# A change to a kernel

A Trainium2 kernel in Tile. Each change is traced through the code before it is run; then its result is given, and at the end why.

## The inputs

From the reference program:

~~~python
D_MODEL = 1024
BATCH = 1
SEQ = 256
DEPTH = 1
HEAD_DIM = 64
CONV_WIDTH = D_MODEL // 4
RET_WIDTH = D_MODEL // 4
ATT_WIDTH = D_MODEL // 2
MIX_WIDTH = CONV_WIDTH + RET_WIDTH + ATT_WIDTH
RET_HEADS = RET_WIDTH // HEAD_DIM
ATT_HEADS = ATT_WIDTH // HEAD_DIM
CONV_K = 31
RET_CHUNK = 128
MOBA_BLOCK = 256
MOBA_TOPK = 3
Q_CHUNK = 32
RMS_EPS = 1e-6
LN_EPS = 1e-5
NEG = -1e30
IN_SIZES = (CONV_WIDTH, CONV_WIDTH, CONV_WIDTH,
            RET_WIDTH, RET_WIDTH, RET_WIDTH, RET_WIDTH,
            ATT_WIDTH, ATT_WIDTH, ATT_WIDTH, ATT_WIDTH)
IN_WIDTH = sum(IN_SIZES)
SPLIT_POINTS = tuple(int(s) for s in np.cumsum(IN_SIZES)[:-1])
kernel_name = "hymba_conv_retention_moba_hybrid"
_drawn_inputs = setup_inputs
def setup_inputs(seed: int = 0) -> dict:
    key = jax.random.key(seed)
    ks = jax.random.split(key, 12)
    f32 = jnp.float32
    x = jax.random.normal(ks[0], (BATCH, SEQ, D_MODEL), f32)
    norm_g = 1.0 + 0.05 * jax.random.normal(ks[1], (DEPTH, D_MODEL), f32)
    w_in = jax.random.normal(ks[2], (DEPTH, D_MODEL, IN_WIDTH), f32) * D_MODEL ** -0.5
    conv_w = jax.random.normal(ks[3], (DEPTH, CONV_K, CONV_WIDTH), f32) * CONV_K ** -0.5
    conv_b = 0.02 * jax.random.normal(ks[4], (DEPTH, CONV_WIDTH), f32)
    conv_ln_g = 1.0 + 0.05 * jax.random.normal(ks[5], (DEPTH, CONV_WIDTH), f32)
    conv_ln_b = 0.02 * jax.random.normal(ks[6], (DEPTH, CONV_WIDTH), f32)
    conv_pw_w = jax.random.normal(ks[7], (DEPTH, CONV_WIDTH, CONV_WIDTH), f32) * CONV_WIDTH ** -0.5
    conv_pw_b = 0.02 * jax.random.normal(ks[8], (DEPTH, CONV_WIDTH), f32)
    w_out = jax.random.normal(ks[9], (DEPTH, MIX_WIDTH, D_MODEL), f32) * MIX_WIDTH ** -0.5
    final_g = 1.0 + 0.05 * jax.random.normal(ks[10], (D_MODEL,), f32)
    return {"x": x, "norm_g": norm_g, "w_in": w_in, "conv_w": conv_w, "conv_b": conv_b,
            "conv_ln_g": conv_ln_g, "conv_ln_b": conv_ln_b, "conv_pw_w": conv_pw_w,
            "conv_pw_b": conv_pw_b, "w_out": w_out, "final_g": final_g}
def setup_inputs(seed=0):
    import zlib
    import numpy as np
    out = dict(_drawn_inputs(seed))
    spreads = {}
    factors = {'conv_b': 8.0, 'conv_ln_g': 5.448, 'conv_ln_b': 8.0, 'conv_pw_b': 8.0}
    for name, (base, spread) in spreads.items():
        noise = np.random.default_rng([zlib.crc32(name.encode()), seed]).standard_normal(out[name].shape)
        drawn = base * np.exp(spread * noise) if base else spread * noise
        out[name] = __import__('jax').numpy.asarray(drawn.astype(out[name].dtype))
    for name, factor in factors.items():
        out[name] = (out[name] * factor).astype(out[name].dtype)
    return out
~~~

## The kernel

This version passes the check below.

~~~python
from contextlib import ExitStack
import numpy as np
import concourse.bass as bass
import concourse.tile as tile
from concourse import mybir
from concourse.masks import make_identity
from concourse._compat import with_exitstack
F32 = mybir.dt.float32
BF16 = mybir.dt.bfloat16
F32R = mybir.dt.float32r
AF = mybir.ActivationFunctionType
ALU = mybir.AluOpType
PSUM = bass.MemoryType.PSUM
P = 128
SEQ = 256
D = 1024
KC = D // P
HD = 64
TAPS = 31
RET_HEADS = 4
ATT_HEADS = 8
GW = 512
WARM = 7
RAW, PARTS = 7, 8
WIDE = SEQ + 1024
SPLIT_AHEAD, LOAD_AHEAD = 4, 6
ON_DVE = set(range(13))
A_VAL, A_GLU, A_GATE, R_Q, R_K, R_V, R_GATE, M_Q, M_K, M_V, M_GATE = (
    0, 256, 512, 768, 1024, 1280, 1536, 1792, 2304, 2816, 3328)
FIRST = [(A_VAL, P), (A_GLU, P), (A_VAL + P, P), (A_GLU + P, P), (R_V, 256), (R_GATE, 256)]
STEPS = ["rq0", "rk0", "rq1", "rk1", "ag0", "ag1"] + [f"mv{i}" for i in range(4)] + \
    [f"mg{i}" for i in range(4)] + ["mq0", "pw"] + [f"{a}{i}" for i in range(4) for a in ("mq", "mk")][1:]
SLOT = {"rq": R_Q, "rk": R_K, "ag": A_GATE, "mg": M_GATE, "mq": M_Q, "mk": M_K}
ROW = {"mv": M_V}
CH = 32
LAST = 256
FILL = {"rq0": 4, "rk0": 5, "rq1": 4, "rk1": 4, "ag0": 4, "ag1": 5, "mv0": 5, "mv1": 5, "mv2": 5, "mv3": 5, "mg0": 5,
        "mg1": 5, "mg2": 6}
@with_exitstack
def hybrid(ctx: ExitStack, tc: tile.TileContext, x0, xw, xn, wi, wo, taps, pw, fg, dec, bias, out):
    nc = tc.nc
    const = ctx.enter_context(tc.tile_pool(name="const", bufs=1))
    rawp = ctx.enter_context(tc.tile_pool(name="rawp", bufs=RAW))
    hlp = ctx.enter_context(tc.tile_pool(name="hlp", bufs=PARTS))
    work = ctx.enter_context(tc.tile_pool(name="work", bufs=2))
    psum = ctx.enter_context(tc.tile_pool(name="psum", bufs=6, space=PSUM))
    accp = ctx.enter_context(tc.tile_pool(name="accp", bufs=2, space=PSUM))
    ctx.enter_context(tc.manual_schedule())
    def bank(name):
        return psum.tile([P, 512], F32, name=name, tag="ps")
    def side(name):
        return accp.tile([P, 512], F32, name=name, tag="acc")
    w_of = lambda n: nc.const_aps.tensor(1.0, [P, n], BF16)
    p_warm = side("p_warm")
    for _ in range(WARM):
        nc.tensor.matmul(p_warm, w_of(P), w_of(512), start=True, stop=True)
    nc.tensor.matmul(p_warm[:, :256], w_of(P), w_of(256), start=True, stop=True)
    tiny = const.tile([P, 2], F32, name="tiny")
    nc.gpsimd.memset(tiny, 0.0)
    nc.scalar.activation(tiny[:, 1:2], tiny[:, 0:1], AF.Sigmoid)
    mhalf = const.tile([P, 8], F32, name="mhalf")
    nc.gpsimd.memset(mhalf, -0.5)
    ident = const.tile([P, P], F32, name="ident")
    make_identity(nc, ident)
    u = const.tile([P, 2, TAPS - 1 + SEQ], F32, name="u")
    nc.gpsimd.memset(u[:, :, :TAPS - 1], 0.0)
    units = []
    CUTS = [(-SEQ, 256, 512, 1024)] + [(-SEQ, 512, 1024)] * 2 + [(-SEQ, 1024)] * (KC - 3)
    for k in range(KC):
        for a, b in zip(CUTS[k], CUTS[k][1:]):
            units.append((xw[k], SEQ + a, b - a, f"g{k}_{max(a, 0)}"))
    ROWS = len(units)
    at_step, off = {}, 0
    for name in STEPS:
        at_step[name] = len(units)
        if name == "pw":
            units.append((pw, 0, 512, name))
        else:
            units.append((wi, off, 2 * GW, name))
            off += 2 * GW
    WO = len(units)
    units += [(wo, h * KC * GW + 2 * i * GW, 2 * GW, f"o{h}_{i}") for i in range(4) for h in range(2)]
    raws, parts, raw_x = {}, {}, {}
    def load(j):
        src, off, n, name = units[j]
        raws[j] = rawp.tile([P, WIDE], F32, name="raw_" + name, tag="raw")[:, :n]
        nc.sync.dma_start(out=raws[j], in_=src[:, off:off + n])
        if name[0] == "g" and name.endswith("_0"):
            k = int(name[1])
            raw_x[k], raws[j] = raws[j][:, :SEQ], raws[j][:, SEQ:]
    def high(j):
        n, name = raws[j].shape[1], units[j][3]
        hi = hlp.tile([P, 1024], F32R, name="hi_" + name, tag="hi")[:, :n]
        lo = hlp.tile([P, 1024], F32R, name="lo_" + name, tag="lo")[:, :n]
        nc.scalar.copy(out=hi, in_=raws[j])
        parts[j] = hi, lo
    def low(j):
        hi, lo = parts[j]
        eng = nc.vector if j in ON_DVE else nc.gpsimd
        eng.tensor_tensor(out=lo, in0=raws.pop(j), in1=hi.bitcast(F32), op=ALU.subtract)
    at = {"load": 0, "split": 0}
    def ahead(j):
        while at["load"] < min(len(units), j + LOAD_AHEAD + 1) or at["split"] < min(len(units), j + SPLIT_AHEAD + 1):
            if at["split"] < min(at["load"], j + SPLIT_AHEAD + 1) and at["load"] - at["split"] >= RAW - 1 or \
                    at["load"] >= min(len(units), j + LOAD_AHEAD + 1):
                high(at["split"])
                low(at["split"])
                at["split"] += 1
            else:
                load(at["load"])
                extra.get(at["load"], lambda: None)()
                at["load"] += 1
    first_sb = const.tile([P, CH + SEQ + 256], F32, name="first_sb", tag="xt_dec")
    xh = const.tile([P, KC, SEQ], F32R, name="xh")
    xl = const.tile([P, KC, SEQ], F32R, name="xl")
    xn_sb = const.tile([P, 2, D], F32, name="xn_sb")
    ch = const.tile([P, CH], F32, name="ch")
    cb = [ch[:, 8 + c:9 + c] for c in range(2)]
    lng = [ch[:, 10 + c:11 + c] for c in range(2)]
    lnb = [ch[:, 12 + c:13 + c] for c in range(2)]
    pwb = [ch[:, 14 + c:15 + c] for c in range(2)]
    tp = const.tile([P, 2, TAPS], F32, name="tp")
    dec_sb = const.tile([P, RET_HEADS, 384], F32, name="dec_sb", tag="xt_dec")
    bias_sb = {0: const.tile([P, 4, 384], F32, name="bias0")}
    fg_sb = const.tile([P, D], F32, name="fg_sb")
    def load_fg():
        nc.sync.dma_start(out=fg_sb, in_=bass.AP(tensor=fg.tensor, offset=fg.offset, ap=[[0, P], [1, D]]))
    def load_bias(i):
        if i:
            bias_sb[i] = const.tile([P, 4, 384], F32, name="bias1", tag="xt_dec")
        nc.sync.dma_start(out=bias_sb[i], in_=bias[:, 4 * i:4 * i + 4])
    extra = {ROWS + 1: lambda: nc.sync.dma_start(out=tp, in_=taps),
             ROWS + 3: lambda: nc.sync.dma_start(out=dec_sb, in_=dec),
             ROWS + 9: lambda: load_bias(0),
             ROWS + 13: lambda: load_bias(1),
             WO + 7: load_fg}
    def x_chunk(k):
        src, g = raw_x.pop(k), first_sb[:, k:k + 1]
        nc.vector.tensor_scalar(xh[:, k], src, g, None, op0=ALU.mult)
        nc.vector.scalar_tensor_tensor(xl[:, k], src, g, xh[:, k].bitcast(F32), op0=ALU.mult, op1=ALU.subtract)
    def rsqrt(dst, src, n, mul, add):
        t = work.tile([P, 8], F32, name="rs_t", tag="rs_t")[:, :n]
        nc.vector.tensor_scalar(t, src, mul, add, op0=ALU.mult, op1=ALU.add)
        nc.gpsimd.tensor_tensor(out=dst, in0=t, in1=mhalf[:, :n], op=ALU.pow)
    ss = const.tile([P, 2], F32, name="ss")
    rstd = const.tile([P, 2], F32, name="rstd")
    rb_sb = const.tile([P, SEQ], F32, name="rb_sb")
    def square(b):
        junk = work.tile([P, D], BF16, name="junk", tag="junk", bufs=1)
        nc.scalar.activation(junk, xn_sb[:, b], AF.Square, accum_out=ss[:, b:b + 1])
    def mm3(p, lh, ll, rh, rl, first, last):
        nc.tensor.matmul(p, lh, rh, start=first, stop=False)
        nc.tensor.matmul(p, ll, rh, start=False, stop=False)
        return nc.tensor.matmul(p, lh, rl, start=False, stop=last)
    pa = [bank(f"p_a{i}")[:, :SEQ] for i in range(4)]
    pv = [bank("p_rv0"), side("p_rv1")]
    def first_block(k, pieces):
        for w, part in ((0, 0), (0, 1), (1, 0)):
            for a, hi, lo in pieces:
                wt, xs = lo if w else hi, xl if part else xh
                flags = dict(start=(k == 0 and w == 0 and part == 0), stop=(k == KC - 1 and w == 1))
                n = wt.shape[1]
                for c in range(a // P, min(4, (a + n) // P)):
                    nc.tensor.matmul(pa[c], wt[:, c * P - a:(c + 1) * P - a], xs[:, k], **flags)
                if a + n > GW:
                    for b in range(2):
                        nc.tensor.matmul(pv[b], xs[:, k, b * P:(b + 1) * P], wt[:, n - GW:], **flags)
    j = 0
    nc.sync.dma_start(out=first_sb, in_=x0)
    raw_x[0], raws[0] = first_sb[:, CH:CH + SEQ], first_sb[:, CH + SEQ:]
    for k in range(KC):
        mine = list(range(j, j + len(CUTS[k]) - 1))
        for m in mine:
            if m:
                load(m)
        if k in (3, 5):
            nc.sync.dma_start(out=xn_sb[:, k // 4], in_=xn[:, k // 4])
        high(mine[0])
        x_chunk(k)
        low(mine[0])
        for m in mine[1:]:
            high(m)
            low(m)
        if k in (5, 6):
            square(k - 5)
        if k == 6:
            rsqrt(rstd, ss, 2, 1.0 / D, 1e-6)
        for m, a in zip(mine, CUTS[k]):
            first_block(k, [(max(a, 0), *parts.pop(m))])
        j += len(mine)
    nc.vector.tensor_copy(out=ch, in_=first_sb[:, :CH])
    at["load"] = at["split"] = ROWS
    ahead(ROWS - 1)
    rb = side("p_rb")
    for b in range(2):
        nc.tensor.matmul(rb[:, b * P:(b + 1) * P], rstd[:, b:b + 1].to_broadcast([P, P]), ident, start=True, stop=True)
    nc.scalar.copy(out=rb_sb, in_=rb[:, :SEQ])
    mv = const.tile([P, 2, 512], F32, name="mv")
    mgate = const.tile([P, 4, SEQ], F32, name="mgate")
    rv = const.tile([P, 2, 256], F32, name="rv")
    rgate = const.tile([P, 2, 256], F32, name="rgate")
    def slot(name, between):
        hi, lo = parts.pop(at_step[name])
        p = bank("p_" + name)[:, :SEQ]
        for k in range(KC):
            s = slice(k * P, (k + 1) * P)
            nc.tensor.matmul(p, hi[:, s], xh[:, k], start=(k == 0), stop=False)
            nc.tensor.matmul(p, hi[:, s], xl[:, k], start=False, stop=False)
        for f in between:
            f()
        for k in range(KC):
            s = slice(k * P, (k + 1) * P)
            nc.tensor.matmul(p, lo[:, s], xh[:, k], start=False, stop=(k == KC - 1))
        return p
    row_banks = {}
    def row(name, between):
        hi, lo = parts.pop(at_step[name])
        g, i = name[:2], int(name[2])
        if i == 0:
            row_banks[g] = [bank(f"p_{g}{b}") for b in range(2)]
        for w in range(2):
            if w:
                for f in between:
                    f()
            for k in (2 * i, 2 * i + 1):
                s = slice((k % 2) * GW, (k % 2 + 1) * GW)
                for part in range(2 - w):
                    for b in range(2):
                        nc.tensor.matmul(row_banks[g][b], (xl if part else xh)[:, k, b * P:(b + 1) * P],
                                         (lo if w else hi)[:, s], start=(k == 0 and w == 0 and part == 0),
                                         stop=(k == KC - 1 and w == 1))
        return row_banks[g]
    def scaled(dst, p):
        nc.vector.tensor_tensor(out=dst, in0=p, in1=rb_sb, op=ALU.mult)
    yh = const.tile([P, KC, SEQ], F32R, name="yh")
    yl = const.tile([P, KC, SEQ], F32R, name="yl")
    def put_y(c, src):
        nc.scalar.copy(out=yh[:, c], in_=src)
        nc.vector.tensor_tensor(out=yl[:, c], in0=src, in1=yh[:, c].bitcast(F32), op=ALU.subtract)
    agate = const.tile([P, 2, SEQ], F32, name="agate")
    sh = const.tile([P, 2, SEQ], F32R, name="sh")
    sll = const.tile([P, 2, SEQ], F32R, name="sll")
    acc = [const.tile([P, SEQ], F32, name=f"acc{c}") for c in range(2)]
    sums = [side(f"sums{c}")[:, :SEQ] for c in range(2)]
    todo = [(c, t) for t in range(TAPS) for c in range(2)]
    def glu(c, val, gl):
        sg = work.tile([P, SEQ], F32, name="sg", tag="sg", bufs=1)
        scaled(sg, gl)
        nc.scalar.activation(sg, sg, AF.Sigmoid)
        scaled(val, val)
        nc.vector.tensor_tensor(out=u[:, c, TAPS - 1:], in0=val, in1=sg, op=ALU.mult)
    def fill(n):
        for c, t in todo[:n]:
            w = tp[:, c, t:t + 1]
            if t == 0:
                nc.vector.tensor_scalar(sums[c], u[:, c, :SEQ], w, cb[c], op0=ALU.mult, op1=ALU.add)
            else:
                to = acc if t == TAPS - 1 else sums
                nc.vector.scalar_tensor_tensor(to[c], u[:, c, t:t + SEQ], w, sums[c],
                                               op0=ALU.mult, op1=ALU.add)
        del todo[:n]
    yn = const.tile([P, 2, 256], F32, name="yn")
    def conv_norm():
        for b in range(2):
            p = bank(f"p_ln{b}")
            for c in range(2):
                nc.tensor.transpose(p[:, c * P:(c + 1) * P], acc[c][:, b * P:(b + 1) * P], ident)
            s6 = work.tile([P, 6], F32, name="ln_s", tag="ln_s")
            mvv = work.tile([P, 2], F32, name="ln_mv", tag="ln_mv")
            rs = work.tile([P, 1], F32, name="ln_r", tag="ln_r")
            nc.vector.bn_stats(out=s6, in_=p[:, :256])
            nc.vector.bn_aggr(out=mvv, in_=s6)
            rsqrt(rs, mvv[:, 1:2], 1, 1.0, 1e-5)
            norms.append((b, p, mvv, rs))
    norms = []
    def conv_scale():
        for b, p, mvv, rs in norms:
            nc.vector.tensor_scalar(yn[:, b], p[:, :256], mvv[:, 0:1], rs, op0=ALU.subtract, op1=ALU.mult)
    def conv_back():
        for c in range(2):
            p = bank(f"p_z{c}")[:, :SEQ]
            for b in range(2):
                nc.tensor.transpose(p[:, b * P:(b + 1) * P], yn[:, b, c * P:(c + 1) * P], ident)
            nc.scalar.activation(sh[:, c], p, AF.Silu, bias=lnb[c], scale=lng[c])
            nc.scalar.activation(p, p, AF.Silu, bias=lnb[c], scale=lng[c])
            nc.vector.tensor_tensor(out=sll[:, c], in0=p, in1=sh[:, c].bitcast(F32), op=ALU.subtract)
    def conv_point():
        pwh, pwl = parts.pop(at_step["pw"])
        for c in range(2):
            p = bank(f"p_pw{c}")[:, :SEQ]
            for k in range(2):
                s = slice(k * 256 + c * P, k * 256 + (c + 1) * P)
                mm3(p, pwh[:, s], pwl[:, s], sh[:, k], sll[:, k], k == 0, k == 1)
            nc.vector.scalar_tensor_tensor(p, p, pwb[c], agate[:, c], op0=ALU.add, op1=ALU.mult)
            put_y(c, p)
    rq, rk, st = {}, {}, {}
    def heads(p, name):
        t = work.tile([P, SEQ], F32, name=name, tag=name)
        scaled(t, p)
        return t
    def ret_scores(c):
        ps = [bank(f"p_st{2 * c + a}") for a in range(2)]
        for lhs, rhs, o, n in ((slice(0, P), slice(0, SEQ), 0, 256), (slice(P, SEQ), slice(P, SEQ), 256, P)):
            for a in range(2):
                r = slice(HD * a, HD * (a + 1))
                nc.tensor.matmul(ps[a][:, o:o + n], rk[c][r, lhs], rq[c][r, rhs], start=True, stop=True)
        for a in range(2):
            h = 2 * c + a
            st[h] = work.tile([P, 384], F32, name=f"st{h}", tag="st", bufs=4)
            nc.vector.tensor_tensor(out=st[h], in0=ps[a][:, :384], in1=dec_sb[:, h], op=ALU.mult)
    yr = const.tile([P, 2, 256], F32, name="yr")
    rets = []
    def ret_values():
        for b in range(2):
            p = bank(f"p_ro{b}")
            for h in range(RET_HEADS):
                hs = slice(h * HD, (h + 1) * HD)
                nc.tensor.matmul(p[:, hs], st[h][:, b * P:(b + 1) * P], rv[:, 0, hs], start=True, stop=(b == 0))
                if b:
                    nc.tensor.matmul(p[:, hs], st[h][:, SEQ:], rv[:, 1, hs], start=False, stop=True)
            mv_ = work.tile([P, RET_HEADS, 2], F32, name="gn_mv", tag="gn_mv")
            s6 = {}
            for h in range(RET_HEADS):
                hs = slice(h * HD, (h + 1) * HD)
                s6[h] = work.tile([P, 6], F32, name="gn_s", tag="gn_s", bufs=4)
                nc.vector.bn_stats(out=s6[h], in_=p[:, hs])
            for h in range(RET_HEADS):
                nc.vector.bn_aggr(out=mv_[:, h], in_=s6[h])
            rs = work.tile([P, RET_HEADS], F32, name="gn_r", tag="gn_r")
            rsqrt(rs, mv_[:, :, 1], RET_HEADS, 1.0, 1e-5)
            g3 = rgate[:, b].rearrange("p (h d) -> p h d", d=HD)
            nc.gpsimd.tensor_tensor(out=g3, in0=g3, in1=rs[:, :, None].to_broadcast([P, RET_HEADS, HD]), op=ALU.mult)
            p3 = p[:, :256].rearrange("p (h d) -> p h d", d=HD)
            nc.vector.tensor_tensor(out=p3, in0=p3, in1=mv_[:, :, 0:1].to_broadcast([P, RET_HEADS, HD]),
                                    op=ALU.subtract)
            rets.append(p)
    def ret_back():
        for b, p in enumerate(rets):
            nc.vector.tensor_tensor(out=yr[:, b], in0=p[:, :256], in1=rgate[:, b], op=ALU.mult)
        for c in range(2):
            p = bank(f"p_yr{c}")[:, :SEQ]
            for b in range(2):
                nc.tensor.transpose(p[:, b * P:(b + 1) * P], yr[:, b, c * P:(c + 1) * P], ident)
            put_y(2 + c, p)
    mq, mk, pt, pr = {}, {}, {}, {}
    def scores(hp):
        ps = [bank(f"p_sc{hp}{a}") for a in range(2)]
        for lhs, n, o in ((slice(P, 256), 256, 0), (slice(0, P), P, 256)):
            for a in range(2):
                r = slice(HD * a, HD * (a + 1))
                nc.tensor.matmul(ps[a][:, o:o + n], mq[hp][r, lhs], mk[hp][r, :n], start=True, stop=True)
        soft = []
        for a in range(2):
            h = 2 * hp + a
            pr[h] = work.tile([P, 384], F32, name="pr", tag="st", bufs=4)
            mn = work.tile([P, 2], F32, name="mn", tag="mn", bufs=4)
            sm = work.tile([P, 2], F32, name="sm", tag="sm", bufs=4)
            halves = ((1, slice(0, 256)), (0, slice(256, 384)))
            for b, s in halves:
                nc.vector.tensor_tensor_reduce(ps[a][:, s], ps[a][:, s], bias_sb[h // 4][:, h % 4, s], -0.125, 3.0e38,
                                               ALU.add, ALU.min, mn[:, b:b + 1])
                nc.scalar.activation(ps[a][:, s], ps[a][:, s], AF.Exp, bias=mn[:, b:b + 1], scale=-1.0,
                                     accum_out=sm[:, b:b + 1])
            soft.append((pr[h], ps[a], sm, halves))
        for p, e, sm, halves in soft:
            ri = work.tile([P, 2], F32, name="ri", tag="ri", bufs=4)
            nc.vector.reciprocal(ri, sm)
            for b, s in halves:
                nc.vector.tensor_scalar(p[:, s], e[:, s], ri[:, b:b + 1], None, op0=ALU.mult)
    def turn(hp):
        for a in range(2):
            h = 2 * hp + a
            p = bank(f"p_pt{h}")
            for o, s in ((0, 256), (P, 0), (256, P)):
                nc.tensor.transpose(p[:, o:o + P], pr[h][:, s:s + P], ident)
            pt[h] = work.tile([P, 384], F32, name="pt", tag="pt", bufs=4)
            (nc.scalar.copy if a else nc.vector.tensor_copy)(out=pt[h], in_=p[:, :384])
    def values(hp):
        p = bank(f"p_o{hp}")[:, :SEQ]
        for part in range(2):
            for a in range(2):
                h = 2 * hp + a
                hs, r = slice(h * HD, (h + 1) * HD), slice(HD * a, HD * (a + 1))
                if part == 0:
                    nc.tensor.matmul(p[r], mv[:, 0, hs], pt[h][:, :256], start=True, stop=False)
                else:
                    nc.tensor.matmul(p[r, P:], mv[:, 1, hs], pt[h][:, 256:], start=False, stop=True)
        nc.vector.tensor_tensor(out=p, in0=p, in1=mgate[:, hp], op=ALU.mult)
        put_y(4 + hp, p)
    first, mid, then = {}, {}, {}
    def plan(table, name, f, *args):
        table.setdefault(name, []).append(lambda: f(*args))
    def after(name, n):
        order = [s for s in STEPS if s != "pw"] + [f"o{k}" for k in range(4)]
        return order[order.index(name) + n]
    for c in range(2):
        plan(mid, after("rk1", 1), ret_scores, c)
    plan(mid, "mv0", ret_values)
    plan(then, "mv3", ret_back)
    plan(then, "mg3", conv_norm)
    plan(then, "mq0", conv_scale)
    plan(mid, "mk0", conv_back)
    plan(mid, "mk0", lambda: nc.scalar.activation(tiny[:, 1:2], tiny[:, 0:1], AF.Exp))
    plan(mid, "mk1", conv_point)
    for hp in range(4):
        k = f"mk{hp}"
        if hp > 1:
            plan(mid, after(k, 1), values, hp - 2)
        plan(mid, after(k, 1), scores, hp)
        plan(mid, after(k, 3), turn, hp)
    plan(mid, "o3", values, 2)
    plan(mid, "o3", values, 3)
    glu(0, pa[0], pa[1])
    glu(1, pa[2], pa[3])
    for b in range(2):
        nc.scalar.activation(rgate[:, b], pv[b][:, 256:], AF.Silu, scale=rstd[:, b:b + 1])
        nc.scalar.activation(rv[:, b], pv[b][:, :256], AF.Copy, scale=rstd[:, b:b + 1])
    for name in STEPS:
        g, i = name[:2], name[-1]
        ahead(at_step[name])
        for f in first.get(name, ()):
            f()
        between = mid.get(name, ())
        if g == "pw":
            for f in between:
                f()
        elif g in ROW:
            ps = row(name, between)
            if i == "3":
                for b in range(2):
                    nc.scalar.activation(mv[:, b], ps[b], AF.Copy, scale=rstd[:, b:b + 1])
        else:
            p = slot(name, between)
            if g in ("ag", "mg"):
                t = (agate if g == "ag" else mgate)[:, int(i)]
                scaled(t, p)
                nc.scalar.activation(t, t, AF.Silu)
            else:
                {"rq": rq, "rk": rk, "mq": mq, "mk": mk}[g][int(i)] = heads(p, g)
        for f in then.get(name, ()):
            f()
        fill(FILL.get(name, 0))
    ss2 = const.tile([P, 2, 2], F32, name="ss2")
    ps = {}
    def out_part(half, b, c0, k):
        p = ps[half, b, c0]
        n = p.shape[1]
        hi, lo = parts[WO + 2 * (k // 2) + half]
        c0 += (k % 2) * GW
        s = slice(b * P, (b + 1) * P)
        mm3(p, yh[:, k, s], yl[:, k, s], hi[:, c0:c0 + n], lo[:, c0:c0 + n], k == 0, k == KC - 1)
    keys = [(half, b, c0, n) for b in range(2) for half in range(2)
            for c0, n in (((0, LAST), (LAST, GW - LAST)) if half and b else ((0, GW),))]
    for half, b, c0, n in keys:
        ps[half, b, c0] = (side if half and b else bank)(f"p_out{half}{b}{c0}")[:, :n]
    for k in range(4):
        ahead(WO + 2 * k)
        for half, b, c0, _ in keys[:2]:
            out_part(half, b, c0, k)
        for f in mid.get(f"o{k}", ()):
            f()
        for half, b, c0, _ in keys[2:]:
            out_part(half, b, c0, k)
        for f in then.get(f"o{k}", ()):
            f()
    late = []
    for b in range(2):
        rs = slice(b * P, (b + 1) * P)
        y = xn_sb[:, b]
        yg = rawp.tile([P, WIDE], F32, name="yg", tag="raw")[:, :D]
        junk = work.tile([P, D], BF16, name="junk", tag="junk", bufs=1)
        t = work.tile([P, 3], F32, name="fin_t", tag="fin_t")
        r = work.tile([P, 1], F32, name="fin_r", tag="fin_r")
        for i, (half, _, c0) in enumerate(key for key in ps if key[1] == b):
            for k in range(4, 8):
                out_part(half, b, c0, k)
            p = ps[half, b, c0]
            cs = slice(half * GW + c0, half * GW + c0 + p.shape[1])
            nc.vector.tensor_tensor(out=y[:, cs], in0=p, in1=y[:, cs], op=ALU.add)
            if i == 2:
                sq = work.tile([P, GW - LAST], F32, name="sq", tag="sg", bufs=1)
                nc.vector.tensor_tensor_reduce(sq, y[:, cs], y[:, cs], 1.0 / D, t[:, 1:2], ALU.mult, ALU.add, t[:, 2:3])
                break
            nc.scalar.activation(junk[:, cs], y[:, cs], AF.Square, scale=D ** -0.5, accum_out=ss2[:, b, i:i + 1])
            nc.gpsimd.tensor_tensor(out=yg[:, cs], in0=y[:, cs], in1=fg_sb[:, cs], op=ALU.mult)
            if i == 0 and late:
                late.pop()()
            if i == 1:
                nc.vector.tensor_scalar(t[:, 0:1], ss2[:, b, 0:1], 1e-6, None, op0=ALU.add)
                nc.vector.tensor_tensor(out=t[:, 1:2], in0=t[:, 0:1], in1=ss2[:, b, 1:2], op=ALU.add)
        nc.gpsimd.tensor_tensor(out=r, in0=t[:, 1 + b:2 + b], in1=mhalf[:, :1], op=ALU.pow)
        nc.scalar.activation(y[:, :GW], yg[:, :GW], AF.Copy, scale=r)
        nc.scalar.dma_start(out=out[rs, :GW], in_=y[:, :GW])
        if b:
            nc.vector.scalar_tensor_tensor(y[:, cs], y[:, cs], r, fg_sb[:, cs], op0=ALU.mult, op1=ALU.mult)
            nc.sync.dma_start(out=out[rs, cs], in_=y[:, cs])
            cs = slice(GW, cs.start)
            nc.vector.tensor_scalar(y[:, cs], yg[:, cs], r, None, op0=ALU.mult)
            nc.sync.dma_start(out=out[rs, cs], in_=y[:, cs])
        else:
            def other_half(rs=rs, y=y, yg=yg, r=r):
                nc.vector.tensor_scalar(y[:, GW:], yg[:, GW:], r, None, op0=ALU.mult)
                nc.sync.dma_start(out=out[rs, GW:], in_=y[:, GW:])
            late.append(other_half)
def _constants():
    h = np.arange(RET_HEADS, dtype=np.float64)
    log_g = np.log1p(-np.exp2(-5.0 - h))
    j = np.arange(P)[:, None]
    i = np.arange(SEQ)[None, :]
    diff = np.concatenate([i - j, (i - j)[:, :P]], axis=1).astype(np.float64)
    dec = np.where(diff >= 0, np.exp(log_g[:, None, None] * np.maximum(diff, 0.0)), 0.0) * HD ** -0.5
    p = np.arange(P)[:, None]
    d = np.concatenate([P + p - np.arange(SEQ)[None, :], p - np.arange(P)[None, :]], axis=1).astype(np.float64)
    slopes = 8.0 * 2.0 ** (-8.0 * (np.arange(ATT_HEADS) + 1.0) / ATT_HEADS)
    bias = -slopes[:, None] * np.where(d >= 0, d, 1e35)[:, None, :]
    return (np.ascontiguousarray(dec.transpose(1, 0, 2).astype(np.float32)), bias.astype(np.float32))
def kernel(x, norm_g, w_in, conv_w, conv_b, conv_ln_g, conv_ln_b, conv_pw_w, conv_pw_b, w_out, final_g):
    import concourse.bacc as _bacc
    from concourse.bass_utils import run_bass_kernel_spmd as _run
    f = lambda a: np.ascontiguousarray(np.asarray(a))
    x2 = f(x)[0]
    w3 = f(w_in)[0].reshape(KC, P, -1).transpose(1, 0, 2)
    groups = []
    for name in STEPS:
        if name[:2] in SLOT:
            groups.append([(SLOT[name[:2]] + int(name[2]) * P, P)])
        elif name[-1] == "0" and name[:2] in ROW:
            groups.append([(ROW[name[:2]], GW)])
    wi = np.concatenate(
        [np.concatenate([w3[:, :, a:a + n] for a, n in g], axis=2).reshape(P, -1) for g in groups], axis=1)
    wo3 = f(w_out)[0].reshape(KC, P, D).transpose(1, 0, 2)
    wo = np.concatenate([wo3[:, :, h * GW:(h + 1) * GW].reshape(P, -1) for h in range(2)], axis=1)
    by_part = lambda a: f(a)[0].reshape(-1, P).T
    chan = np.concatenate([by_part(norm_g), by_part(conv_b), by_part(conv_ln_g), by_part(conv_ln_b),
                           by_part(conv_pw_b), np.zeros((P, 16), np.float32)], axis=1)
    dec, bias = _constants()
    xt = x2.reshape(SEQ, KC, P).transpose(1, 2, 0)
    xw = np.concatenate([xt] + [w3[:, :, a:a + n].transpose(1, 0, 2) for a, n in FIRST], axis=2)
    arrays = {
        "x0": np.concatenate([chan, xw[0, :, :SEQ + 256]], axis=1),
        "xw": xw,
        "xn": x2.reshape(2, P, D).transpose(1, 0, 2),
        "wi": wi,
        "wo": wo,
        "taps": f(conv_w)[0].reshape(TAPS, 2, P).transpose(2, 1, 0),
        "pw": f(conv_pw_w)[0].reshape(2, P, 256).transpose(1, 0, 2).reshape(P, -1),
        "fg": f(final_g),
        "dec": dec,
        "bias": bias,
    }
    arrays = {"in_" + k: np.ascontiguousarray(v) for k, v in arrays.items()}
    nc = _bacc.Bacc("TRN2", target_bir_lowering=False, num_devices=1)
    args = [nc.dram_tensor(k, v.shape, mybir.dt.from_np(v.dtype), kind="ExternalInput").ap()
            for k, v in arrays.items()]
    args.append(nc.dram_tensor("out_0", (SEQ, D), F32, kind="ExternalOutput").ap())
    with tile.TileContext(nc, schedule_with_timeline_sim=True) as tc:
        hybrid(tc, *args)
    r = _run(nc, [arrays], core_ids=[0])
    return r.results[0]["out_0"].reshape(1, SEQ, D)
~~~

## The check

Each version is built for the chip and then run in the instruction-level simulator with its race detector on. The run must end, and the outputs must be finite and agree with the reference within bounds. A version can fail by a data race, a semaphore race, a deadlock, NaN or inf, wrong values, a read of memory that it has not written, or a refusal by the build. The simulator fills memory that was never written with NaN and refuses most reads of bytes that still belong to an earlier tile. Tile gives a tile its slot at its first write; tiles of one tag take their slots in the order in which the code first writes them, while other ready work may be reordered; a deadlock over slots is found when the kernel is built.

## Change 1, to the kernel above

~~~diff
--- before.py
+++ after.py
@@ -29,13 +29,13 @@
     0, 256, 512, 768, 1024, 1280, 1536, 1792, 2304, 2816, 3328)
 FIRST = [(A_VAL, P), (A_GLU, P), (A_VAL + P, P), (A_GLU + P, P), (R_V, 256), (R_GATE, 256)]
 STEPS = ["rq0", "rk0", "rq1", "rk1", "ag0", "ag1"] + [f"mv{i}" for i in range(4)] + \
-    [f"mg{i}" for i in range(4)] + ["mq0", "pw"] + [f"{a}{i}" for i in range(4) for a in ("mq", "mk")][1:]
+    ["mq0", "pw"] + [f"{a}{i}" for i in range(4) for a in ("mq", "mk")][1:] + [f"mg{i}" for i in range(4)]
 SLOT = {"rq": R_Q, "rk": R_K, "ag": A_GATE, "mg": M_GATE, "mq": M_Q, "mk": M_K}
 ROW = {"mv": M_V}
 CH = 32
 LAST = 256
-FILL = {"rq0": 4, "rk0": 5, "rq1": 4, "rk1": 4, "ag0": 4, "ag1": 5, "mv0": 5, "mv1": 5, "mv2": 5, "mv3": 5, "mg0": 5,
-        "mg1": 5, "mg2": 6}
+FILL = {"rq0": 4, "rk0": 5, "rq1": 4, "rk1": 4, "ag0": 4, "ag1": 5, "mv0": 5, "mv1": 5, "mv2": 5, "mv3": 5, "mq0": 5,
+        "mk0": 5, "mq1": 6}
 @with_exitstack
 def hybrid(ctx: ExitStack, tc: tile.TileContext, x0, xw, xn, wi, wo, taps, pw, fg, dec, bias, out):
     nc = tc.nc
@@ -112,7 +112,7 @@
                 at["load"] += 1
     first_sb = const.tile([P, CH + SEQ + 256], F32, name="first_sb", tag="xt_dec")
     xh = const.tile([P, KC, SEQ], F32R, name="xh")
-    xl = const.tile([P, KC, SEQ], F32R, name="xl")
+    xl = const.tile([P, KC, SEQ], F32R, name="xl", tag="xl")
     xn_sb = const.tile([P, 2, D], F32, name="xn_sb")
     ch = const.tile([P, CH], F32, name="ch")
     cb = [ch[:, 8 + c:9 + c] for c in range(2)]
@@ -342,13 +342,18 @@
             for b in range(2):
                 nc.tensor.transpose(p[:, b * P:(b + 1) * P], yr[:, b, c * P:(c + 1) * P], ident)
             put_y(2 + c, p)
-    mq, mk, pt, pr = {}, {}, {}, {}
+    mq, mk, pt, pr, sc, po = {}, {}, {}, {}, {}, {}
+    def gates():
+        for hp in range(4):
+            nc.scalar.activation(mgate[:, hp], mgate[:, hp], AF.Silu)
     def scores(hp):
-        ps = [bank(f"p_sc{hp}{a}") for a in range(2)]
+        ps = sc[hp] = [bank(f"p_sc{hp}{a}") for a in range(2)]
         for lhs, n, o in ((slice(P, 256), 256, 0), (slice(0, P), P, 256)):
             for a in range(2):
                 r = slice(HD * a, HD * (a + 1))
                 nc.tensor.matmul(ps[a][:, o:o + n], mq[hp][r, lhs], mk[hp][r, :n], start=True, stop=True)
+    def softmax(hp):
+        ps = sc[hp]
         soft = []
         for a in range(2):
             h = 2 * hp + a
@@ -373,10 +378,17 @@
             p = bank(f"p_pt{h}")
             for o, s in ((0, 256), (P, 0), (256, P)):
                 nc.tensor.transpose(p[:, o:o + P], pr[h][:, s:s + P], ident)
-            pt[h] = work.tile([P, 384], F32, name="pt", tag="pt", bufs=4)
+            if h < 4:
+                pt[h] = work.tile([P, 384], F32, name="pt", tag="pt", bufs=4)
+            else:
+                if h == 4:
+                    pt["late"] = const.tile([P, 4, 384], F32, name="pt_late", tag="xl")
+                pt[h] = pt["late"][:, h - 4]
             (nc.scalar.copy if a else nc.vector.tensor_copy)(out=pt[h], in_=p[:, :384])
     def values(hp):
-        p = bank(f"p_o{hp}")[:, :SEQ]
+        if hp % 2 == 0:
+            po[hp // 2] = bank(f"p_o{hp}")
+        p = po[hp // 2][:, hp % 2 * SEQ:(hp % 2 + 1) * SEQ]
         for part in range(2):
             for a in range(2):
                 h = 2 * hp + a
@@ -397,19 +409,23 @@
         plan(mid, after("rk1", 1), ret_scores, c)
     plan(mid, "mv0", ret_values)
     plan(then, "mv3", ret_back)
-    plan(then, "mg3", conv_norm)
-    plan(then, "mq0", conv_scale)
-    plan(mid, "mk0", conv_back)
-    plan(mid, "mk0", lambda: nc.scalar.activation(tiny[:, 1:2], tiny[:, 0:1], AF.Exp))
-    plan(mid, "mk1", conv_point)
+    plan(then, "mk1", conv_norm)
+    plan(then, "mq2", conv_scale)
+    plan(mid, "mk2", conv_back)
+    plan(mid, "mk2", lambda: nc.scalar.activation(tiny[:, 1:2], tiny[:, 0:1], AF.Exp))
+    plan(mid, "mk3", conv_point)
+    for hp, step in ((0, "mq3"), (2, "mg1")):
+        plan(mid, step, scores, hp)
+        plan(mid, step, scores, hp + 1)
+        plan(mid, step, softmax, hp)
+        plan(then, step, softmax, hp + 1)
+    plan(mid, "mg0", turn, 0)
+    plan(then, "mg0", turn, 1)
+    plan(then, "mg3", gates)
+    plan(mid, "o0", turn, 2)
+    plan(mid, "o1", turn, 3)
     for hp in range(4):
-        k = f"mk{hp}"
-        if hp > 1:
-            plan(mid, after(k, 1), values, hp - 2)
-        plan(mid, after(k, 1), scores, hp)
-        plan(mid, after(k, 3), turn, hp)
-    plan(mid, "o3", values, 2)
-    plan(mid, "o3", values, 3)
+        plan(mid, "o2", values, hp)
     glu(0, pa[0], pa[1])
     glu(1, pa[2], pa[3])
     for b in range(2):
@@ -434,7 +450,8 @@
             if g in ("ag", "mg"):
                 t = (agate if g == "ag" else mgate)[:, int(i)]
                 scaled(t, p)
-                nc.scalar.activation(t, t, AF.Silu)
+                if g == "ag":
+                    nc.scalar.activation(t, t, AF.Silu)
             else:
                 {"rq": rq, "rk": rk, "mq": mq, "mk": mk}[g][int(i)] = heads(p, g)
         for f in then.get(name, ()):
~~~

### Trace

**Step 1: the diff, hunk by hunk.**
- `STEPS`: the four `mg` steps move behind `mk3`. The order becomes `mv3, mq0, pw, mk0, mq1, mk1, mq2, mk2, mq3, mk3, mg0..mg3, o0..o3`. `FILL` moves its last three entries to `mq0`, `mk0`, `mq1`.
- `xl` gets an explicit tag `"xl"` in the one-slot `const` pool.
- `gates`, `sc` and `po` are new. `scores` is split into `scores` and `softmax`.
- `turn`: `pt` of heads 4 to 7 goes to `pt_late` on tag `"xl"`. `values` puts two head pairs into one PSUM bank.
- The plan: `conv_norm` after `mk1`, `conv_scale` after `mq2`, `conv_back` inside `mk2`, `conv_point` inside `mk3`, `scores(0)` and `scores(1)` inside `mq3`, `scores(2)` and `scores(3)` inside `mg1`, turns in `mg0`, `o0`, `o1`, all `values` in `o2`.
- The `mg` steps lose their own Silu; `gates` does it after `mg3`.

**Step 2: order of the weights.** Does the host still pack what the device reads? `groups` and `units` both run over `STEPS`, and each non-`pw` unit takes `2 * GW` columns. They move together, so the offsets agree.

**Step 3: the convolution taps.** `FILL` sums to 4+5+4+4+4+5 = 26, plus 20 for `mv0..mv3`, plus 5+5+6 = 62. That is 31 taps by two channels. The last ones run after `mq1`, and `conv_norm` follows at `mk1`, so `acc` is written first.

**Step 4: `pt_late` on the `xl` slot.** `xl` is 8·256·4 = 8192 bytes per partition, and `pt_late` is 4·384·4 = 6144, so it fits. The last reader of `xl` is the first loop of `slot("mg3")`. `turn(2)` writes `pt_late` inside `o0`, later in the code. Heads 4 to 7 index it 0 to 3, and `pt["late"]` is made at h == 4, before h == 5. This closes.

**Step 5: two head pairs in one bank.** `values(0)` writes columns 0 to 255, `values(1)` columns 256 to 511. Could the second `start=True` spoil the first group? The Trainium skill's PSUM page says that `first_mm` clears bits, not data, over the bank and the written quadrants. `values(0)` has issued its `stop=True` matmuls before `values(1)` starts, so the first sum is not added to again. Its finished data survives.

**Step 6: the gates.** `scaled(t, p)` writes each `mgate[:, i]`, `gates` applies Silu after `mg3`, and `values` reads in `o2`. The bytes are written before the read.

**Step 7: the split weights for `pw`.** `parts[at_step["pw"]]` is popped in `conv_point`, now inside `mk3`, seven units later. Can `hi` run out of its eight slots? With `SPLIT_AHEAD` 4, at step j the live units are `pw` and j to j+4, which is six. Slots come from a free pool, so unit pw+8 can take a slot of a unit already consumed. Space alone does not block here, provided the slots are not handed out strictly in rotation.

**Step 8: the `mq` and `mk` tiles.** `heads` does `t = work.tile([P, SEQ], F32, name=name, tag=name)` in `work`, which has `bufs=2`. `heads` is not in the diff. The tag `"mq"` therefore has two slots, and so does `"mk"`.
- First trip: `mq0` takes slot 0 at the end of step `mq0`; `mk0` takes slot 0 of its tag.
- Second: `mq1` and `mk1` take the second slots.
- Third: at the end of step `mq2`, `scaled(t, p)` makes the first write to `mq[2]`. Both slots are held by `mq[0]` and `mq[1]`.

Who frees `mq[0]`? Its only reader is `scores(0)`, with `mq[hp][r, lhs]`. The old plan ran it at `after("mk0", 1)`, which is `mq1`, ahead of this write. The new plan has `(0, "mq3")`, two steps later.

**Step 9: does that wait close a cycle?** On VectorE, the order in the code is: the multiply of `heads` for `mq2`, then `conv_scale` from `plan(then, "mq2", conv_scale)`. The first waits for `scores(0)`.

On TensorE, the order is: `slot("mq2")`, the first half of `slot("mk2")`, then `conv_back`, then the rest of `mk2`, then the first half of `mq3`, then `scores(0)`. `conv_back` transposes `yn`, which only `conv_scale` writes.

So `scores(0)` stands behind the `yn` transposes on TensorE, those wait for `conv_scale`, `conv_scale` stands behind the `mq[2]` multiply on VectorE, and that waits for `scores(0)`. The Trainium skill's PSUM page calls the VectorE queue strict FIFO and says matmuls start and complete in program order. In this order the cycle cannot open.

**Step 10: can reordering escape it?** If the scheduler could hoist `conv_scale` over the blocked multiply, `yn` would appear, TensorE would reach `scores(0)`, and the banks would suffice: `p_mq2`, `p_mk2`, `p_mq3` and the two `p_sc0` banks make five of six. The escape therefore depends on freedom to reorder. The kernel enters `tc.manual_schedule()`, whose name points to the written order being kept; its body is not printed.

**Step 11: the same wait elsewhere.** `mk[2]` needs the slot of `mk[0]`, also freed only by `scores(0)`, and `mq[3]` and `mk[3]` need those freed by `scores(1)`. The `"st"` tag fares better: `pr` 0 to 3 fill its four slots in `mq3`, and `turn(0)` and `turn(1)` read them in `mg0`, before `mg1` writes the next four.

**Step 12: weighing.** The data path closes at the weights, taps, `pt_late`, the shared bank and the gates. What remains is three live query tiles on a two-slot tag, with the release placed behind work that needs the blocked engine. In the written order it is certain, and it would be met while the kernel is built. The forecast is a deadlock over the `mq` slots; the remaining chance lies in the scheduler moving `conv_scale` ahead.

Verdict before the run: it deadlocks (chance of passing: 14 in 100).

### Result

The version deadlocked.

~~~text
DeadlockException: Deadlock detected!
Tile mq_1032 (needed by I-1033, InstTensorTensor from kernel.py::234) is waiting for a slot of tag 'mq' (without tag= or offset=, a tile's tag is its name) of pool 'work' (bufs=2); all of that tag's slots are held by mq_856, mq_938.
Tile raw_o1_2_1400 (needed by I-1401, InstDMACopy from kernel.py::87) is waiting for a slot of tag 'raw' of pool 'rawp' (bufs=7); all of that tag's slots are held by raw_mg2_1001, raw_mg3_1036, raw_o0_0_1082, raw_o0_1_1224, raw_o0_2_1368, raw_o1_0_1171, raw_o1_1_1280.
If the tiles on a line above must be live at the same time, raise bufs= for their tag or give some of them another tag.
  line 573, in kernel: with tile.TileContext(nc, schedule_with_timeline_sim=True) as tc:
~~~

## Trying a fix

Steps 8 and 9 found it: mq_1032, first written by I-1033 at line 234, is mq2, and mq_856 and mq_938 are mq0 and mq1 on two slots. The raw_o1_2_1400 line follows: `high` of raw_mg2_1001 stands behind the blocked `conv_back` on ScalarE. Step 11's mk gets the same cure.

~~~diff
--- before.py
+++ after.py
@@ -296,5 +296,5 @@
     rq, rk, st = {}, {}, {}
     def heads(p, name):
-        t = work.tile([P, SEQ], F32, name=name, tag=name)
+        t = work.tile([P, SEQ], F32, name=name, tag=name[1], bufs=4)
         scaled(t, p)
         return t
~~~

Two tags of four slots replace four tags of two, so `work` still reserves 8192 bytes for these tiles. `rq` and `rk` end at `ag0`; mq2 and mq3 can reuse their slots without `scores(0)`, and so can mk2 and mk3. The `ps` tag reaches five live banks in `mq3`, `mg1` and `o2`, and `pw` leaves six split units live. The remaining risk is a hidden fault in `pt_late` or the shared `values` bank. Chance of passing: 88 in 100.

The patched version passed the check.

The run confirms that four slots per shared tag remove the deadlock and that the version builds and agrees with the reference; it was not run on a chip. It does not show which queue closed the cycle. The patch cures the fault and gives up no part of the change; three slots per tag would do by count.

## Why change 1 failed

The rule, from the code and the message: a tag has `bufs` slots, and a slot returns only after its tile's last use, here a read. When a reader is moved behind a further first write of that tag and the tag has no slot to spare, that write waits for the reader; it is a deadlock when the reader in turn needs work that stands behind the write and may not be scheduled ahead of it, here under `tc.manual_schedule()`.

In the kernel before, `scores(0)` ran inside `mq1` and `scores(1)` inside `mq2`, each before the third and the fourth query were written.

On a chip. The build stops while the instructions are being ordered, so no program exists and nothing reaches a chip.

The trace in hindsight. Step 8 decided it, with two `mq` slots and a third query written before `scores(0)`; step 9 closed the cycle. Recounts agree: 62 taps, and `pw` consumed seven units later.

Step 10's bank count is short. With `conv_scale` alone moved ahead, `p_z0` and `p_z1` would stay held by the VectorE subtracts of `conv_back`, which are also written after the blocked multiply, and seven banks would be wanted of six. Five holds only if those subtracts move ahead too.

Step 10 rested on the unprinted body of `manual_schedule`; the result fits `conv_scale` staying behind the blocked multiply, though the message does not name it. Step 7 left slot rotation open; the patched version keeps the same `hi` and `lo` code and builds, which settles that doubt. The trace did not foresee the secondary `raw` line.

To carry over. When a change moves a consumer such as `scores` later, count how many tiles of its operands' tag are written before it, and check whether the blocked write precedes, on its engine, work that the consumer's engine needs first.
